# A change to a kernel

A Trainium2 kernel in raw Bass. Each change is traced through the code before it is run; then its result is given, and at the end why.

## The inputs

From the reference program:

~~~python
D_MODEL = 1024
BATCH = 1
SEQ = 1024
DEPTH = 1
DEC_BATCH = 8
DEC_SEQ = 1
PAST_LEN = 1024
PAGE_SIZE = 128
NSA_HEADS = 8
NSA_KV_HEADS = 2
HEAD_DIM = 64
NSA_GROUP = NSA_HEADS // NSA_KV_HEADS
NSA_WIDTH = NSA_HEADS * HEAD_DIM
KV_WIDTH = NSA_KV_HEADS * HEAD_DIM
CMP_BLOCK = 32
SLC_BLOCK = 64
SLC_TOPN = 16
WINDOW = 512
QUERY_BLOCK = 128
ATTN_SCALE = HEAD_DIM ** -0.5
RET_HEADS = 8
RET_KDIM = 64
RET_VDIM = 64
RET_WIDTH = RET_HEADS * RET_VDIM
RET_CHUNK = 128
ROPE_BASE = 10000.0
REL_BUCKETS = 32
REL_MAX_DIST = 1024
EPS = 1e-6
MIX_WIDTH = NSA_WIDTH + RET_WIDTH
SPLIT_WIDTHS = (NSA_WIDTH, KV_WIDTH, KV_WIDTH, KV_WIDTH, KV_WIDTH, KV_WIDTH, KV_WIDTH,
                3 * NSA_HEADS, NSA_WIDTH, RET_HEADS * RET_KDIM, RET_HEADS * RET_KDIM, RET_WIDTH, RET_WIDTH)
IN_WIDTH = sum(SPLIT_WIDTHS)
SPLIT_POINTS = tuple(int(v) for v in np.cumsum(SPLIT_WIDTHS)[:-1])
kernel_name = 'hybrid_nsa_retention_step'
_drawn_inputs = setup_inputs
def setup_inputs(seed: int = 0) -> dict:
    key = jax.random.key(seed)
    ks = jax.random.split(key, 24)
    n_pages = PAST_LEN // PAGE_SIZE
    n_phys = (DEC_BATCH * n_pages * 5) // 4
    win_buf = min(WINDOW, PAST_LEN)
    nrm = lambda k, shape, scale: jax.random.normal(k, shape, jnp.float32) * scale
    pool = (n_phys, PAGE_SIZE, NSA_KV_HEADS, HEAD_DIM)
    flat_in = CMP_BLOCK * HEAD_DIM
    return {
        'x_prompt': nrm(ks[0], (BATCH, SEQ, D_MODEL), 1.0),
        'x_sample': nrm(ks[1], (DEC_BATCH, DEC_SEQ, D_MODEL), 1.0),
        'cache_cmp_k': nrm(ks[2], pool, 1.0),
        'cache_cmp_v': nrm(ks[3], pool, 1.0),
        'cache_slc_k': nrm(ks[4], pool, 1.0),
        'cache_slc_v': nrm(ks[5], pool, 1.0),
        'cache_win_k': nrm(ks[6], (DEC_BATCH, win_buf, NSA_KV_HEADS, HEAD_DIM), 1.0),
        'cache_win_v': nrm(ks[7], (DEC_BATCH, win_buf, NSA_KV_HEADS, HEAD_DIM), 1.0),
        'state_ret': nrm(ks[8], (DEC_BATCH, RET_HEADS, RET_KDIM, RET_VDIM), 1.0),
        'page_table': jax.random.permutation(ks[9], n_phys)[:DEC_BATCH * n_pages].reshape(DEC_BATCH, n_pages).astype(jnp.int32),
        'norm_g': 1.0 + nrm(ks[10], (D_MODEL,), 0.02),
        'w_in': nrm(ks[11], (D_MODEL, IN_WIDTH), D_MODEL ** -0.5),
        'q_norm_g': 1.0 + nrm(ks[12], (HEAD_DIM,), 0.02),
        'k_norm_g': 1.0 + nrm(ks[13], (HEAD_DIM,), 0.02),
        'cmp_pe_k': nrm(ks[14], (CMP_BLOCK, HEAD_DIM), 0.1),
        'cmp_w1_k': nrm(ks[15], (flat_in, HEAD_DIM), flat_in ** -0.5),
        'cmp_w2_k': nrm(ks[16], (HEAD_DIM, HEAD_DIM), HEAD_DIM ** -0.5),
        'cmp_pe_v': nrm(ks[17], (CMP_BLOCK, HEAD_DIM), 0.1),
        'cmp_w1_v': nrm(ks[18], (flat_in, HEAD_DIM), flat_in ** -0.5),
        'cmp_w2_v': nrm(ks[19], (HEAD_DIM, HEAD_DIM), HEAD_DIM ** -0.5),
        'rel_bias': nrm(ks[20], (REL_BUCKETS, NSA_HEADS), 0.5),
        'ret_gn_g': 1.0 + nrm(ks[21], (RET_WIDTH,), 0.02),
        'w_out': nrm(ks[22], (MIX_WIDTH, D_MODEL), MIX_WIDTH ** -0.5),
    }
def setup_inputs(seed=0):
    import zlib
    import numpy as np
    out = dict(_drawn_inputs(seed))
    spreads = {}
    factors = {'cache_slc_k': 6.616,
     'cache_slc_v': 5.36,
     'q_norm_g': 8.0,
     'k_norm_g': 2.808,
     'cmp_pe_k': 8.0,
     'cmp_pe_v': 6.726,
     'rel_bias': 2.704,
     'ret_gn_g': 7.542}
    for name, (base, spread) in spreads.items():
        noise = np.random.default_rng([zlib.crc32(name.encode()), seed]).standard_normal(out[name].shape)
        drawn = base * np.exp(spread * noise) if base else spread * noise
        out[name] = jnp.asarray(drawn.astype(out[name].dtype))
    for name, factor in factors.items():
        out[name] = (out[name] * factor).astype(out[name].dtype)
    return out
~~~

## The kernel

This version passes the check below. Parts that the changes do not touch are left out, as marked.

~~~python
import math
from contextlib import ExitStack
import numpy as np
import concourse.bass as bass
from concourse import mybir
from concourse.alu_op_type import AluOpType as ALU
ACT = mybir.ActivationFunctionType
AX = mybir.AxisListType.X
F32 = mybir.dt.float32
F32R = mybir.dt.float32r
I32 = mybir.dt.int32
P = 128
D = 1024
T = 1024
TT = T // P
NT = TT + 1
B = 8
ROWS = T + B
KT = D // P
H, HKV, G, HD = 8, 2, 4, 64
KVW = HKV * HD
PAGES = 8
N_PHYS = 80
WIN = 512
EPS = 1e-6
MASK = -1e30
FLOOR = -1e29
C_Q, C_KV, C_WG, C_ZN, C_QR, C_KR, C_VR, C_ZR = 0, 512, 1024, 1304, 1816, 2328, 2840, 3352
GROUPS = [("qr", C_QR, 512), ("kr", C_KR, 512), ("vr", C_VR, 512), ("zr", C_ZR, 512),
          ("zn", C_ZN, 512), ("wg", C_WG, 280), ("kv", C_KV, 512), ("q", C_Q, 512)]
KIND = [g[0] for g in GROUPS]
NG = len(GROUPS)
CB = 32
NBP = T // CB
# ... lines 35 to 41 left out
L_SAMPLE = L_SLC + L_SWIN + L_SCMP + 1
L_TABLE = O_NEW + 32
# ... lines 44 to 48 left out
def view(ap, *dims):
    return bass.AP(ap.tensor, ap.offset, [list(ap.ap[0])] + [list(d) for d in dims])
def dram(ap, offset, *dims):
    return bass.AP(ap.tensor, ap.offset + offset, [list(d) for d in dims])
def f32(ap):
    return ap.bitcast(F32)
class Chain:
    def __init__(self, engine, semaphore):
        self.engine, self.semaphore, self.n = engine, semaphore, 0
    def step(self, instruction):
        self.n += 1
        instruction.then_inc(self.semaphore, 1)
        return self.n
    def sync(self, n=None):
        self.engine.wait_ge(self.semaphore, n or self.n)
class Memory:
    def __init__(self, nc, at):
        self.nc, self.at = nc, at
    def put(self, name, shape, dtype=F32):
        size = (4 * int(np.prod(shape[1:])) + 31) // 32 * 32
        tensor = self.nc.alloc_sbuf_tensor_at(name, list(shape), dtype, offset=self.at)
        self.at += size
        return tensor
class Shared:
    def __init__(self, nc):
        self.nc, self.semaphores = nc, []
    def semaphore(self, name):
        self.semaphores.append(self.nc.alloc_semaphore(name=name))
# ... lines 77 to 84 left out
    s.ident = m.put("ident", [P, P])
    s.small = m.put("small", [P, S_WIDTH])
    s.gates = m.put("gates", [P, NT, 24])
# ... lines 88 to 91 left out
    m.at = 16512 + 3 * 1024
    s.kh = m.put("k_high", [P, 2, HKV, T], F32R)
    s.k_region = 16512 + 3 * 1024
    s.kl = m.put("k_low", [P, 2, HKV, T], F32R)
    s.v_region = m.at
    s.v = m.put("v_nat", [P, 2, TT, KVW])
    s.rq_region = m.at
    s.qs = m.put("q_stack", [P, H, T], F32R)
    m.at = s.rq_region
# ... lines 101 to 104 left out
    s.x_region = m.at
# ... lines 106 to 112 left out
    s.st = m.put("stage", [P, 2, 512])
# ... lines 114 to 123 left out
    hot = m.put("one_hot", [33, L_TABLE])
    tab = m.put("bias_table", [H, L_TABLE])
    with ExitStack() as ctx:
        sem = s.semaphore
# ... lines 128 to 130 left out
        norm_ready, turned, high_ready, low_ready = (
            sem("norm_ready"), sem("turned"), sem("high_ready"), sem("low_ready"))
# ... lines 133 to 181 left out
            def high(t):
                n = rows_of(t)
                for half in range(2):
                    i = 2 * t + half
                    act.wait_ge(turned, i + 1)
                    nc.scalar.activation(s.xh[:, 4 * half:4 * half + 4, P * t:P * t + n],
                                         view(s.ps[:, i % 4, 0:1], [P, 4], [1, n]), ACT.Copy).then_inc(high_ready, 1)
# ... lines 189 to 212 left out
            def low(t):
                n = rows_of(t)
                for half in range(2):
                    i = 2 * t + half
                    dve.wait_ge(high_ready, i + 1)
                    cols = (slice(None), slice(4 * half, 4 * half + 4), slice(P * t, P * t + n))
                    nc.vector.tensor_tensor(s.xl[cols], view(s.ps[:, i % 4, 0:1], [P, 4], [1, n]), f32(s.xh[cols]),
                                            ALU.subtract).then_inc(low_ready, 1)
                if t < N_HOT:
                    dve.wait_ge(tab_out, t + 1)
                    w = min(512, L_TABLE - 512 * t)
                    nc.vector.tensor_copy(tab[:, 512 * t:512 * t + w], s.ps[0:H, 6 + t % 2, 0:w]).then_inc(tab_kept, 1)
# ... lines 225 to 265 left out
def project(nc, s, io):
# ... lines 267 to 282 left out
    m.at = s.k_region
    last = Memory(nc, s.st_region + 4096 + 2048 + 256)
# ... lines 285 to 296 left out
    with ExitStack() as ctx:
        sem = s.semaphore
# ... lines 299 to 310 left out
        silu, y_ready, gates_raw = sem("silu_ready"), sem("y_ready"), sem("gates_raw")
# ... lines 312 to 485 left out
            def high(bank, to, scale=1.0):
                nc.scalar.activation(to, bank, ACT.Copy, scale=scale).then_inc(k_high, 1)
# ... lines 488 to 533 left out
        def _(dve):
# ... lines 535 to 629 left out
            def post(i):
# ... lines 631 to 633 left out
                if kind in ("wg", "kv"):
# ... lines 635 to 643 left out
                    if t < TT:
                        bank = view(s.ps[:, 3 if kind == "wg" else 4, :], [P, 2], [1, P])
# ... lines 646 to 649 left out
                if kind == "q":
                    for half in range(2):
                        dve.wait_ge(k_high, hi + half + 1)
                        if t < TT:
                            to = s.qs[HD:P, 4 * half:4 * half + 4, cols]
# ... lines 655 to 661 left out
            for g in range(NG):
                for t in range(NT):
# ... lines 664 to 673 left out
                    if KIND[g] == "vr":
# ... lines 675 to 679 left out
                        if t >= 1:
# ... lines 681 to 683 left out
                            for e in range(2):
                                at = slice(HD * e, HD * e + HD)
                                ins = nc.vector.tensor_tensor(state[at, e:H:2, :], faded[at, e:H:2, :],
# ... lines 687 to 696 left out
        def _(pe):
            def proj(i):
# ... lines 699 to 702 left out
                for k in range(KT):
# ... lines 704 to 709 left out
                    ins = nc.tensor.matmul(out, s.xl[:, k, rows], s.wh[:, k, 0:w], start=False, stop=(k == KT - 1))
# ... lines 711 to 757 left out
            def post(i):
                kind, t = kind_of(i), i % NT
                n = rows_of(t)
                st = s.st[0:n, i % 2, :]
                one = s.ident[0:n, 0:n]
# ... lines 763 to 809 left out
def retention_norm(nc, s, dve, own, cen, n, bank, out_sem, out_value, free_sem, free_value, cen_ready, gn_sq, gn_mean):
    heads = lambda ap: view(ap, [HD, H], [1, HD])
# ... lines 812 to 833 left out
    s.d_region = m.at
def compress(nc, s, io):
# ... lines 836 to 854 left out
    with ExitStack() as ctx:
        sem = s.semaphore
# ... lines 857 to 859 left out
        turned, evacuated, first_out, prompt_out, silu_out = sem("c_turned"), sem("c_evacuated"), sem("c_first_out"), sem("c_prompt_out"), sem("c_silu")
# ... lines 861 to 865 left out
        OUT_BANK = [6, 7, 5]
        tiles = [(P * j, P) for j in range(2)] + [(NBS, NBP)]
        def load_pages(engine, u, some, loaded=raw_in):
# ... lines 869 to 871 left out
            if u >= SLOTS:
                engine.wait_ge(turned, 2 * (u - SLOTS + 1))
# ... lines 874 to 878 left out
        def _(sp):
# ... lines 880 to 897 left out
        def _(pool):
# ... lines 899 to 911 left out
        def _(act):
            own = Chain(act, a_steps)
            for kv in range(2):
# ... lines 915 to 919 left out
                if kv == 0:
                    nc.scalar.activation(hid[:, :, NBS:NBS + NBP], view(s.ps[:, 5, 0:1], [NBP, 2], [1, NBP]), ACT.Silu).then_inc(silu_out, 1)
                for j, (_, n) in enumerate(tiles):
# ... lines 923 to 927 left out
                    elif j < 2:
                        nc.scalar.activation(cvs0[:, j, :], s.ps[:, OUT_BANK[j], 0:KVW], ACT.Copy).then_inc(value_kept, 1)
                    else:
                        act.wait_ge(zeroed, 3)
                        for g in range(G):
                            for h in range(HKV):
                                ins = nc.scalar.activation(cvd[NBP * g:NBP * g + NBP, h, g, :], s.ps[0:NBP, OUT_BANK[2], HD * h:HD * h + HD], ACT.Copy)
                                own.step(ins)
                        own.sync()
                        act.sem_inc(value_kept, 1)
                if kv == 0:
                    act.wait_ge(key_turned, 3)
                    nc.scalar.activation(ckh[:], view(s.ps[:, 3, 0:1], [P, HKV], [1, NBP]), ACT.Copy).then_inc(key_high, 1)
# ... lines 941 to 945 left out
        def _(dve):
            own = Chain(dve, v_steps)
            dve.wait_ge(codes_in, 16 * 5)
            def norm_keys():
                for j, (_, n) in enumerate(tiles):
                    bank = s.ps[0:n, OUT_BANK[j], :]
# ... lines 952 to 957 left out
                    nc.vector.tensor_scalar(stat[0:n, 4:6], stat[0:n, 0:2], 1.0 / HD, EPS, ALU.mult, ALU.add).then_inc(meaned, 1)
# ... lines 959 to 970 left out
                    dve.sem_inc(normed, 1)
# ... lines 972 to 974 left out
            for kv in range(2):
                for b in range(B):
# ... lines 977 to 979 left out
                    for half in range(2):
                        i = 2 * u + half
                        dve.wait_ge(turned, i + 1)
                        nc.vector.tensor_tensor(view(kcs[:, 0, NBP * b + 16 * half:NBP * b + 16 * half + 1], [1, 16], [NBS, CB]),
                                                view(s.ps[:, i % 3, 0:1], [CB, 16], [1, CB]),
                                                view(pet[:, kv, 0:1], [0, 16], [1, CB]), ALU.add).then_inc(evacuated, 1)
# ... lines 986 to 989 left out
            own.step(nc.vector.tensor_tensor(s.ck_l[:], view(s.ps[:, 3, 0:1], [P, HKV], [1, NBP]), f32(ckh[:]), ALU.subtract))
# ... lines 991 to 995 left out
        def _(pe):
            def turn(u):
                pe.wait_ge(raw_in[u % SLOTS], 16 * (PAGES - len(POOL_PAGES)) * (u // SLOTS + 1))
                pe.wait_ge(raw_in_pool[u % SLOTS], 16 * len(POOL_PAGES) * (u // SLOTS + 1))
                for half in range(2):
# ... lines 1001 to 1003 left out
                    for j in range(4):
                        last = nc.tensor.transpose(s.ps[:, i % 3, P * j:P * j + P], raw[:, u % SLOTS, 4 * half + j, :], s.ident[:])
                    last.then_inc(turned, 1)
            def second(kv):
                for j, (c0, n) in enumerate(tiles):
                    pe.wait_ge(silu_out, (1 if j < 2 else 2) if kv == 0 else 3)
                    nc.tensor.matmul(s.ps[0:n, OUT_BANK[j], 0:KVW], hid[:, kv, c0:c0 + n], w2[:, kv, :], start=True, stop=True).then_inc(second_out, 1)
            def turn_keys(j):
# ... lines 1012 to 1014 left out
                if j < 2:
                    nc.tensor.transpose(s.ps[:, 3, 0:P], nat[:], s.ident[:]).then_inc(key_turned, 1)
                else:
                    pe.wait_ge(key_kept, 2)
                    for h in range(HKV):
                        last = nc.tensor.transpose(s.ps[:, 3, P * h:P * h + NBP], dup[0:NBP, h, :, :].rearrange("p a d -> p (a d)"), s.ident[0:NBP, 0:NBP])
                    last.then_inc(key_turned, 1)
            def first(kv, half):
                cols = slice(NBS // 2 * half, NBS // 2 * (half + 1))
# ... lines 1024 to 1027 left out
            for kv in range(2):
                for b in range(B):
                    turn(B * kv + b)
                    if b == 4:
                        if kv == 0:
                            pe.wait_ge(consts_in, 16 * 8)
                            for j in range(2):
                                for i in range(CB):
                                    last = nc.tensor.matmul(s.ps[:, 5, NBP * j:NBP * j + NBP], w1[:, j, i, :], s.kct[:, j, CB * i:CB * i + NBP],
# ... lines 1037 to 1039 left out
                            pe.wait_ge(silu_out, 2)
                        first(kv, 0)
                    if kv == 1 and b == 1:
                        for j in range(2):
                            turn_keys(j)
                        turn_keys(2)
                if kv == 1:
                    pe.wait_ge(silu_out, 2)
                    pe.wait_ge(normed, 3)
                first(kv, 1)
# ... lines 1050 to 1123 stand in the diff
        block = ctx.enter_context(nc.Block())
        @block.sync
        def _(sp):
            sp.dma_start(relx[0:32, :], io["rel_bias"]).then_inc(small_in, 16)
            sp.dma_start(hot[:], io["c_hot_cmp"]).then_inc(small_in, 16)
            rows = lambda h, first: io["skew"][bass.ds(h, 1), first:first + P * L_FULL].rearrange("a (p c) -> (a p) c", c=L_FULL)
            with sp.Fori(0, H) as h:
# ... lines 1131 to 1137 stand in the diff
                sp.dma_start(zt[:, t % 2, :], io["zn"][P * t:P * t + P, :]).then_inc(z_in[t % 2], 16)
                if t >= 1:
                    sp.wait_ge(y_ready, t)
                    sp.dma_start(io["y"][P * (t - 1):P * t, 0:512], yt[:, (t - 1) % 2, :]).then_inc(y_out[(t - 1) % 2], 16)
            sp.wait_ge(y_ready, TT)
            sp.dma_start(io["y"][T - P:T, 0:512], yt[:, (TT - 1) % 2, :]).then_inc(y_out[(TT - 1) % 2], 16)
            for b in range(2):
                sp.wait_ge(y_out[b], 16 * TT // 2)
        @block.gpsimd
        def _(pool):
# ... lines 1148 to 1175 stand in the diff
            def exp(u):
                t, br, h, n = units[u]
                if br == "c":
# ... lines 1179 to 1210 stand in the diff
                    exp(i - 1)
# ... lines 1212 to 1224 stand in the diff
            own = Chain(dve, v_steps)
            step, sync, tt, ts = own.step, own.sync, nc.vector.tensor_tensor, nc.vector.tensor_scalar
# ... lines 1227 to 1318 stand in the diff
                    bias(i)
                if i >= 2 and units[i - 2][1] == "c":
# ... lines 1321 to 1337 stand in the diff
                    pe.wait_ge(biased, u - 1)
                q = lambda h: s.qs[:, h, P * t:P * t + P]
                b0 = 2 * (u % 2)
                if br == "c":
                    for h in range(H):
                        out = s.ps[:, b0, NBP * h:NBP * h + NBP]
                        nc.tensor.matmul(out, q(h), s.ck_h[:, h // G, :], start=True, stop=False)
                        last = nc.tensor.matmul(out, q(h), s.ck_l[:, h // G, :], start=False, stop=True)
# ... lines 1346 to 1404 stand in the diff
                    score(i)
                upto = due[i] if i < n_u else n_k + tail
                for k in range(done, upto):
                    if k < n_k:
                        turn(k)
                    if 0 <= k - LW < n_k:
                        weigh(k - LW)
                    gi = out_of(k - LB)
                    if gi is not None:
                        give_back(gi)
                done = upto
def finish(nc, s, io):
    a = Memory(nc, s.k_region)
# ... lines 1418 to 1420 left out
    ktr = a.put("keys_turned", [P, 2, T + WIN])
    assert a.at <= s.kct_region
    v_last = Memory(nc, ktr_at).put("values_last", [P, PAGES + 4, KVW])
    m = Memory(nc, s.d_region)
# ... lines 1425 to 1428 left out
    vs = Memory(nc, raw_at).put("values", [P, 5, PAGES + 4, KVW])
    kraw = m.put("keys_raw", [P, 2, PAGES + 4, P])
    yt = m.put("y_rows_in", [P, 2, D])
# ... lines 1432 to 1436 left out
    bias = m.put("bias_sample", [R_, L_SAMPLE])
    so = Memory(nc, m.at).put("s_out", [2, B * 4 * HD])
    sc = m.put("logits", [R_, max(T + B + WIN + B, B * 4 * HD)])
    pc = m.put("p_compressed", [R_, 4, NBP])
# ... lines 1441 to 1443 left out
    groups = m.put("group_sum", [R_, R_])
# ... lines 1445 to 1449 left out
    ptc = m.put("pt_compressed", [P, 2, G, H])
# ... lines 1451 to 1460 left out
    N1, W0 = T, T + B
    LAST = 2 * TT
    ring = [(("y", 0, half), False) for half in range(2)]
# ... lines 1464 to 1474 left out
    turn_of = {key: r for r, (key, _) in enumerate(ring)}
    taken_by = lambda r: sum(1 for q in range(r + 1) if ring[q][1] == ring[r][1])
    bank = lambda *key: s.ps[:, 4 + turn_of[key] % 2, :]
    with ExitStack() as ctx:
        sem = s.semaphore
# ... lines 1480 to 1488 left out
        turned, taken_v, taken_a, scored = sem("d_turned"), sem("d_taken_v"), sem("d_taken_a"), sem("d_scored")
# ... lines 1490 to 1503 left out
        def load_keys(engine, b, some, done):
            if b >= 2:
                engine.wait_ge(turned, turn_of["k", b - 2, 2] + 1)
# ... lines 1507 to 1509 left out
        def load_window_values(engine, b):
            to = vs[:, b, PAGES:PAGES + 4, :] if b < 5 else kraw[:, b - 5, PAGES:PAGES + 4, :] if b < 7 else v_last[:, PAGES:PAGES + 4, :]
            engine.dma_start(to, wins[1][b].rearrange("(a t) c -> t a c", t=P)).then_inc(v_in[b], 16)
        @block.sync
        def _(sp):
# ... lines 1515 to 1517 left out
            def load_y(t):
                if t >= 2:
                    sp.wait_ge(turned, turn_of["y", t - 2, 1] + 1)
                sp.dma_start(yt[:, t % 2, :], io["y"][P * t:P * t + P, :]).then_inc(y_in[t % 2], 16)
# ... lines 1522 to 1526 left out
            def store(t):
                sp.wait_ge(added, 2 * (t + 1))
                to = io["yp"][P * t:P * t + P, :] if t < TT else io["ys"]
                sp.dma_start(to, out[0:rows_of(t), t % 2, :]).then_inc(stored[t % 2], 16)
            sp.dma_start(pages[:], io["page_table"].rearrange("(a b) p -> a (b p)", a=1)).then_inc(page_in, 16)
            load_y(0)
            sp.dma_start(dram(io["scratch"], 0, [24, B], [1, 24]), s.gates[0:B, TT, :]).then_inc(gates_out, 16)
# ... lines 1534 to 1539 left out
            sp.dma_start(groups[:], io["c_group"]).then_inc(small_in, 16)
# ... lines 1541 to 1544 left out
            for t in range(TT):
# ... lines 1546 to 1549 left out
                if t == 0:
                    for r in range(B):
                        sp.dma_start(bias[H * r:H * r + H, :], io["table"][:, O_SLC:O_SLC + L_SAMPLE]).then_inc(bias_in, 16)
# ... lines 1553 to 1562 left out
                if t == 4:
                    load_values(sp, 5, range(PAGES))
                    load_window_values(sp, 5)
                    sp.dma_start(ys[:, 1, :], io["zn"][T:ROWS, :]).then_inc(ys_in, 16)
# ... lines 1567 to 1577 left out
        def _(pool):
            nc.gpsimd.memset(qb[:], 0.0).then_inc(zero_c, 1)
            nc.gpsimd.memset(ptc[:], 0.0).then_inc(zero_c, 1)
# ... lines 1581 to 1589 left out
            pool.dma_start(yr[:, 1, :], io["y"][T:ROWS, 512:1024]).then_inc(r_in, 16)
# ... lines 1591 to 1613 left out
        def _(act):
# ... lines 1615 to 1618 left out
            def split_w(g, k):
                act.wait_ge(w_in[k], 16 * (g + 1))
                nc.scalar.activation(wh[:, k, 512 * g:512 * g + 512], raw[:, k, :], ACT.Copy).then_inc(w_high, 1)
# ... lines 1622 to 1626 left out
            def high(t):
                n = rows_of(t)
                if t >= 2:
                    act.wait_ge(projected, 2 * (t - 1))
                for half in range(2):
                    act.wait_ge(turned, turn_of["y", t, half] + 1)
                    nc.scalar.activation(yh[:, t % 2, 4 * half:4 * half + 4, 0:n],
                                         view(bank("y", t, half)[:, 0:1], [P, 4], [1, n]), ACT.Copy).then_inc(y_high, 1)
# ... lines 1635 to 1652 left out
            for i in range(LAST):
# ... lines 1654 to 1666 left out
                if i in (5, 6, 8, 9, 10, 11):
                    b, part = {5: (4, 0), 6: (4, 1), 8: (6, 0), 9: (6, 1), 10: (7, 0), 11: (7, 1)}[i]
# ... lines 1669 to 1676 left out
        def _(dve):
            own = Chain(dve, v_steps)
            step, sync, tt, ts = own.step, own.sync, nc.vector.tensor_tensor, nc.vector.tensor_scalar
# ... lines 1680 to 1689 left out
            def low(t):
                n = rows_of(t)
                for half in range(2):
                    dve.wait_ge(y_high, 2 * t + half + 1)
                    cols = (slice(None), t % 2, slice(4 * half, 4 * half + 4), slice(0, n))
                    tt(yl[cols], view(bank("y", t, half)[:, 0:1], [P, 4], [1, n]), f32(yh[cols]), ALU.subtract).then_inc(taken_v, 1)
            def add(i):
# ... lines 1697 to 1726 left out
            def retained_norm():
                heads = lambda ap: view(ap, [HD, H], [1, HD])
# ... lines 1729 to 1804 left out
            def weights_turned():
# ... lines 1806 to 1872 left out
            def claim(*key):
                r = turn_of[key]
                if r >= 2:
                    pe.wait_ge(taken_a if ring[r - 2][1] else taken_v, taken_by(r - 2))
                return bank(*key)
# ... lines 1878 to 1989 left out
    with nc.psum_tensor("ps", [P, 8, 512], F32) as ps:
        s.ps = ps
# ... lines 1992 to 2008 left out
    half = HD // 2
# ... lines 2010 to 2017 left out
    scale = HD ** -0.5
# ... lines 2019 to 2034 left out
    masked = dist < 0
# ... lines 2036 to 2085 left out
~~~

## The check

Each version is built for the chip and then run in the instruction-level simulator with its race detector on. The run must end, and the outputs must be finite and agree with the reference within bounds. A version can fail by a data race, a semaphore race, a deadlock, NaN or inf, wrong values, a read of memory that it has not written, or a refusal by the build. The simulator fills memory that was never written with NaN and refuses most reads of bytes that still belong to an earlier tile.

## Change 1, to the kernel above

~~~diff
--- before.py
+++ after.py
@@ -1050,74 +1050,76 @@
                 second(kv)
 R_ = B * H
 def attend_prompt(nc, s, io):
-    RL, RP = 8, 3
+    RP, BANKS = 3, (4, 5, 7)
     m = Memory(nc, s.x_region)
+    lf = m.put("full_logits", [P, H, T])
     full = m.put("bias_full", [P, H, T])
-    wide = m.put("bias_window", [P, H, WIN + P])
     short = m.put("bias_short", [P, H, 2 * NBP])
-    lg = m.put("unit_logits", [P, RL, T])
+    lw = m.put("window_logits", [P, H, WIN + P])
     lc = m.put("block_logits", [P, H * NBP])
-    ph = m.put("weights_high", [P, RP, 512], F32R)
-    pl = m.put("weights_low", [P, RP, 512], F32R)
+    pt = m.put("weights_turned", [P, RP, HKV, 512])
     ptc = m.put("block_weights", [P, H * NBP])
     ot = m.put("out_turned", [P, 2, 512])
-    vhl = m.put("v_split", [P, 2, TT, HKV, 2, HD], F32R)
-    mix = Memory(nc, s.d_region).put("branch_mix", [P, G, HD])
-    st = m.put("a_stats", [P, 96])
+    part = m.put("branch_out", [P, 2, 512])
+    yt = m.put("y_tile", [P, 2, 512])
+    zt = m.put("z_tile", [P, 2, 512])
+    st = m.put("a_stats", [P, 128])
     relx = m.put("rel_bias_masked2", [33, H])
+    one = m.put("ident_rounded", [P, P], F32R)
+    edge = m.put("edge_mask", [P, P])
+    edge_r = m.put("edge_mask_rounded", [P, P], F32R)
     assert m.at <= 229368, m.at
-    hot = Memory(nc, s.x_region + 4 * H * T + 4 * H * (WIN + P) + 4 * H * 2 * NBP).put("one_hot2", [33, NBP * P])
-    nt = Memory(nc, s.rq_region + 4 * H * T).put("out_halves", [P, 2, G, 2, HD])
-    reuse = Memory(nc, s.v_region)
-    yt = reuse.put("y_tile", [P, 2, 512])
-    zt = reuse.put("z_tile", [P, 2, 512])
+    hot = Memory(nc, s.x_region).put("one_hot2", [33, NBP * P])
     units, groups, items, due = [], [], [], []
     for t in range(TT):
         for br in ("f", "w"):
             n = t + 1 if br == "f" else min(t, WIN // P) + 1
-            for kv in range(HKV):
-                gi = len(groups)
-                if br == "f" and kv == 0:
-                    units.append((t, "c", 0, 2))
-                    due.append(len(items))
-                before = len(items)
-                if gi:
-                    items += [(gi - 1, b) for b in range(groups[gi - 1][4])]
-                    if (gi - 1) % 4 == 0:
-                        items.append((gi - 1, "c"))
-                fresh = len(items) - before
-                first_unit = len(units)
-                units += [(t, br, h, n) for h in range(G * kv, G * kv + G)]
-                due += [before, before + -(-fresh // 3), before + -(-2 * fresh // 3), before + fresh]
-                groups.append((t, br, kv, first_unit, n))
+            gi = len(groups)
+            if br == "f":
+                units.append((t, "c", 0, 2))
+                due.append(len(items))
+            before = len(items)
+            if gi:
+                items += [(gi - 1, b) for b in range(groups[gi - 1][3])]
+                if groups[gi - 1][1] == "f":
+                    items.append((gi - 1, "c"))
+            fresh = len(items) - before
+            first_unit = len(units)
+            units += [(t, br, h, n) for h in range(H)]
+            due += [before + -(-fresh * max(0, j - 1) // (H - 2)) for j in range(H)]
+            groups.append((t, br, first_unit, n))
     n_u, n_g = len(units), len(groups)
-    items += [(n_g - 1, b) for b in range(groups[-1][4])]
+    items += [(n_g - 1, b) for b in range(groups[-1][3])]
     n_k = len(items)
     due += [n_k]
-    head_unit = [0]
-    for unit in units:
-        head_unit.append(head_unit[-1] + (unit[1] != "c"))
     items_to = [max(k for k, it in enumerate(items) if it[0] == gi and it[1] != "c") + 1 for gi in range(n_g)]
-    c_item = [next(k for k, it in enumerate(items) if it == (4 * t, "c")) for t in range(TT)]
-    highs_before = [0]
-    for it in items:
-        highs_before.append(highs_before[-1] + (it[1] != "c"))
+    c_item = [next(k for k, it in enumerate(items) if it == (2 * t, "c")) for t in range(TT)]
     out_of = lambda k: items[k][0] if 0 <= k < n_k and items[k][1] != "c" and k + 1 == items_to[items[k][0]] else None
-    bank_uses = lambda gi: gi + gi // 4 + 2
     LW, LO, LB, LS = 2, 2, 4, 5
     HALF = T // 2
-    S_MIN, S_C, S_SCALE, S_SUM = 0, 16, 72, 80
+    S_MIN, S_C, S_SUMS, S_SCALE, S_SUM = 0, 16, 48, 64, 80
     tail = LS + 1
+    ring = []
+    for k in range(n_k + tail):
+        if k < n_k:
+            ring += [((k, "c"), False)] if items[k][1] == "c" else [((k, 0), True), ((k, 1), False)]
+        if 0 <= k - LW < n_k and items[k - LW][1] == "c":
+            ring.append(((k - LW, "sum"), False))
+        if out_of(k - LB) is not None:
+            ring.append(((k - LB, "out"), False))
+    turn_of = {key: r for r, (key, _) in enumerate(ring)}
+    taken_by = lambda r: sum(1 for q in range(r + 1) if ring[q][1] == ring[r][1])
+    last_of = lambda gi: items_to[gi] - 1
+    bank = lambda *key: s.ps[:, BANKS[turn_of[key] % 3], :]
+    turned_to = lambda *key: sum(1 for q in range(turn_of[key] + 1) if ring[q][0][1] != "sum")
     with ExitStack() as ctx:
         sem = s.semaphore
         small_in, near_in, short_out, short_kept = sem("a_small_in"), sem("near_in"), sem("short_out"), sem("short_kept")
-        far_in, wide_ready = sem("far_in"), sem("wide_ready")
+        far_in, edge_set, edge_kept = sem("far_in"), sem("edge_set"), sem("edge_kept")
         z_in = [sem(f"z_in{b}") for b in range(2)]
-        v_high, v_low = sem("v_high"), sem("v_low")
         scored, biased, exped, c_ready = sem("scored"), sem("biased"), sem("exped"), sem("c_ready")
-        turned, high_kept, low_kept = sem("a_turned"), sem("a_high_kept"), sem("a_low_kept")
-        weighed, out_kept, returned, bank_used = sem("weighed"), sem("a_out_kept"), sem("a_returned"), sem("a_bank_used")
-        mixed, scaled = sem("a_mixed"), sem("a_scaled")
+        turned, taken_a, taken_v = sem("a_turned"), sem("a_taken_a"), sem("a_taken_v")
+        weighed, out_kept, scaled, parted = sem("weighed"), sem("a_out_kept"), sem("a_scaled"), sem("a_parted")
         y_added, y_ready = sem("a_y_added"), sem("a_y_ready")
         y_out = [sem(f"a_y_out{b}") for b in range(2)]
         v_steps = sem("a_v_steps")
@@ -1131,7 +1133,6 @@
                 sp.dma_start(full[:, bass.ds(h, 1), HALF:T].rearrange("p a c -> p (a c)"), rows(h, P - 1 + HALF)[:, 0:HALF]).then_inc(near_in, 16)
             with sp.Fori(0, H) as h:
                 sp.dma_start(full[:, bass.ds(h, 1), 0:HALF].rearrange("p a c -> p (a c)"), rows(h, P - 1)[:, 0:HALF]).then_inc(far_in, 16)
-            sp.wait_ge(v_low, 1)
             for t in range(TT):
                 if t >= 2:
                     sp.wait_ge(y_ready, t - 1)
@@ -1148,28 +1149,19 @@
             nc.gpsimd.memset(relx[32:33, :], MASK).then_inc(short_kept, 1)
             pool.wait_ge(short_kept, 1)
             nc.gpsimd.memset(short[:], MASK).then_inc(short_kept, 1)
-            pool.wait_ge(short_kept, 2)
-            pool.wait_ge(near_in, 16 * H)
-            pool.wait_ge(far_in, 16 * H)
-            nc.gpsimd.tensor_copy(wide[:], full[:, :, T - WIN - P:T]).then_inc(wide_ready, 1)
-            pool.wait_ge(wide_ready, 1)
-            nc.gpsimd.affine_select(out=wide[:, :, 0:P], in_=wide[:, :, 0:P], compare_op=ALU.is_gt, fill=MASK, base=0,
-                                    pattern=[[0, H], [1, P]], channel_multiplier=-1).then_inc(wide_ready, 1)
-            pool.wait_ge(wide_ready, 2)
-            for gi, (t, br, kv, _, _) in enumerate(groups):
-                y = view(yt[:, t % 2, 256 * kv:256 * kv + 1], [HD, G], [1, HD])
-                pool.wait_ge(bank_used, bank_uses(gi))
-                nc.gpsimd.tensor_tensor(mix[:], nt[:, gi % 2, :, 0, :], nt[:, gi % 2, :, 1, :], ALU.add).then_inc(mixed, 1)
-                pool.wait_ge(mixed, 2 * gi + 1)
-                pool.wait_ge(scaled, gi + 1)
-                r = S_SCALE + G * (gi % 2)
-                nc.gpsimd.tensor_tensor(mix[:], mix[:], view(st[:, r:r + 1], [1, G], [0, HD]), ALU.mult).then_inc(mixed, 1)
-                pool.wait_ge(mixed, 2 * gi + 2)
-                nc.gpsimd.tensor_tensor(y, y, mix[:], ALU.add).then_inc(y_added, 1)
+            nc.gpsimd.memset(edge[:], 0.0).then_inc(edge_set, 1)
+            pool.wait_ge(edge_set, 1)
+            nc.gpsimd.affine_select(out=edge[:], in_=edge[:], compare_op=ALU.is_gt, fill=MASK, base=0,
+                                    pattern=[[1, P]], channel_multiplier=-1).then_inc(edge_set, 1)
+            pool.wait_ge(edge_set, 2)
+            for gi, (t, br, _, _) in enumerate(groups):
+                y = yt[:, t % 2, :]
+                pool.wait_ge(parted, 3 * t + (2 if br == "f" else 3))
+                nc.gpsimd.tensor_tensor(y, y, part[:, gi % 2, :], ALU.add).then_inc(y_added, 1)
                 pool.wait_ge(y_added, gi + 1)
-                if gi % 4 == 3:
+                if br == "w":
                     pool.wait_ge(z_in[t % 2], 16 * (t // 2 + 1))
-                    nc.gpsimd.tensor_tensor(yt[:, t % 2, :], yt[:, t % 2, :], zt[:, t % 2, :], ALU.mult).then_inc(y_ready, 1)
+                    nc.gpsimd.tensor_tensor(y, y, zt[:, t % 2, :], ALU.mult).then_inc(y_ready, 1)
                     pool.wait_ge(y_ready, t + 1)
         @block.scalar
         def _(act):
@@ -1179,32 +1171,29 @@
                     act.wait_ge(c_ready, t + 1)
                     nc.scalar.activation(lc[:], lc[:], ACT.Exp, scale=-1.0).then_inc(exped, 1)
                 else:
-                    slot = head_unit[u] % RL
-                    at = S_C + 2 * H * (t % 2) + (0 if br == "f" else H) + h
+                    j = 0 if br == "f" else 1
+                    lg = lf if br == "f" else lw
+                    at = S_C + 2 * H * (t % 2) + H * j + h
                     act.wait_ge(biased, u + 1)
-                    if t >= 2 and h % G == 0:
-                        act.wait_ge(scaled, head_unit[u] // G - 7)
-                    nc.scalar.activation(lg[:, slot, 0:P * n], lg[:, slot, 0:P * n], ACT.Exp, scale=-1.0,
-                                         bias=st[:, S_MIN + slot:S_MIN + slot + 1], accum_out=st[:, at:at + 1]).then_inc(exped, 1)
-            def high(k):
+                    if t >= 2 and h == 0:
+                        act.wait_ge(scaled, 2 * (t - 2) + j + 1)
+                    nc.scalar.activation(lg[:, h, 0:P * n], lg[:, h, 0:P * n], ACT.Exp, scale=-1.0,
+                                         bias=st[:, S_MIN + H * j + h:S_MIN + H * j + h + 1], accum_out=st[:, at:at + 1]).then_inc(exped, 1)
+            def keep(k):
                 if items[k][1] == "c":
                     return
-                act.wait_ge(turned, k + 1)
+                act.wait_ge(turned, turned_to(k, 0))
                 if k >= RP:
                     act.wait_ge(weighed, k - RP + 1)
-                nc.scalar.activation(ph[:, k % RP, :], s.ps[:, 4 + k % 2, :], ACT.Copy).then_inc(high_kept, 1)
+                nc.scalar.activation(pt[:, k % RP, 0, :], bank(k, 0), ACT.Copy).then_inc(taken_a, 1)
             def keep_out(gi):
                 act.wait_ge(weighed, items_to[gi])
                 if gi >= 2:
-                    act.wait_ge(returned, gi - 1)
+                    act.wait_ge(turned, turned_to(last_of(gi - 2), "out"))
                 nc.scalar.activation(ot[:, gi % 2, :], s.ps[:, 6, :], ACT.Copy).then_inc(out_kept, 1)
-            def keep_halves(gi):
-                act.wait_ge(returned, gi + 1)
-                if gi >= 2:
-                    act.wait_ge(y_added, gi - 1)
-                nc.scalar.activation(nt[:, gi % 2, :, :, :].rearrange("p g a d -> p (g a d)"), s.ps[:, 7, :], ACT.Copy).then_inc(bank_used, 1)
-            nc.scalar.activation(vhl[:, :, :, :, 0, :].rearrange("p j b h d -> p (j b) h d"),
-                                 s.v[:].rearrange("p j b (h d) -> p (j b) h d", h=HKV), ACT.Copy).then_inc(v_high, 1)
+            nc.scalar.activation(one[:], s.ident[:], ACT.Copy).then_inc(edge_kept, 1)
+            act.wait_ge(edge_set, 2)
+            nc.scalar.activation(edge_r[:], edge[:], ACT.Copy).then_inc(edge_kept, 1)
             done = 0
             for i in range(n_u + 1):
                 if i >= 1:
@@ -1212,13 +1201,10 @@
                 upto = due[i] if i < n_u else n_k + tail
                 for k in range(done, upto):
                     if k < n_k:
-                        high(k)
+                        keep(k)
                     gi = out_of(k - LO)
                     if gi is not None:
                         keep_out(gi)
-                    gi = out_of(k - LS)
-                    if gi is not None:
-                        keep_halves(gi)
                 done = upto
         @block.vector
         def _(dve):
@@ -1227,92 +1213,92 @@
             blocks = lambda ap: view(ap, [NBP, H], [1, NBP])
             heads = lambda ap: view(ap, [HD, H], [1, HD])
             per_head = lambda c, n: view(st[:, c:c + 1], [1, n], [0, HD])
-            gate = lambda t, j, n=H: view(s.gates[:, t, j:j + 1], [3, n])
+            gate = lambda t, j: view(s.gates[:, t, j:j + 1], [3, H])
             def bias(u):
                 t, br, h, n = units[u]
                 dve.wait_ge(scored, u + 1)
                 pair = s.ps[:, 2 * (u % 2):2 * (u % 2) + 2, :].rearrange("p a c -> p (a c)")
                 if br == "c":
                     if t >= 1:
-                        dve.wait_ge(turned, c_item[t - 1] + 1)
+                        dve.wait_ge(turned, turned_to(c_item[t - 1], "c"))
                     v0 = 4 * (TT - 1 - t)
                     l = lc[:]
                     step(nc.vector.scalar_tensor_tensor(blocks(l), blocks(pair), -1.0, view(short[:, 0, v0:v0 + 1], [2 * NBP, H], [1, NBP]),
                                                         ALU.mult, ALU.subtract))
                     sync()
                     dve.sem_inc(biased, 1)
-                    step(nc.vector.tensor_reduce(st[:, 48:56], blocks(l), AX, ALU.min))
+                    step(nc.vector.tensor_reduce(st[:, S_SUMS:S_SUMS + 8], blocks(l), AX, ALU.min))
                     sync()
-                    step(ts(st[:, 56:64], st[:, 48:56], -FLOOR, None, ALU.min))
+                    step(ts(st[:, S_SUMS + 8:S_SUMS + 16], st[:, S_SUMS:S_SUMS + 8], -FLOOR, None, ALU.min))
                     sync()
-                    tt(blocks(l), blocks(l), view(st[:, 56:57], [1, H], [0, NBP]), ALU.subtract).then_inc(c_ready, 1)
+                    tt(blocks(l), blocks(l), view(st[:, S_SUMS + 8:S_SUMS + 9], [1, H], [0, NBP]), ALU.subtract).then_inc(c_ready, 1)
                 else:
-                    v = head_unit[u]
-                    slot = v % RL
-                    if v >= RL:
-                        dve.wait_ge(turned, items_to[v // G - 2])
-                    if P * t == HALF and h == 0:
-                        if br == "f":
-                            dve.wait_ge(far_in, 16 * H)
-                        else:
-                            dve.wait_ge(wide_ready, 2)
-                    strip = full[:, h, T - P * n:T] if br == "f" or P * n <= WIN else wide[:, h, :]
-                    nc.vector.tensor_tensor_reduce(out=lg[:, slot, 0:P * n], in0=pair[:, 0:P * n], in1=strip, scale=-1.0, scalar=-FLOOR,
-                                                   op0=ALU.add, op1=ALU.min, accum_out=st[:, S_MIN + slot:S_MIN + slot + 1]).then_inc(biased, 1)
+                    j = 0 if br == "f" else 1
+                    lg = lf if br == "f" else lw
+                    if t >= 1 and h == 0:
+                        dve.wait_ge(turned, turned_to(last_of(2 * (t - 1) + j), 1))
+                    if P * t == HALF and h == 0 and br == "f":
+                        dve.wait_ge(far_in, 16 * H)
+                    nc.vector.tensor_tensor_reduce(out=lg[:, h, 0:P * n], in0=pair[:, 0:P * n], in1=full[:, h, T - P * n:T], scale=-1.0, scalar=-FLOOR,
+                                                   op0=ALU.add, op1=ALU.min, accum_out=st[:, S_MIN + H * j + h:S_MIN + H * j + h + 1]).then_inc(biased, 1)
             def c_sums(u):
                 t = units[u][0]
                 dve.wait_ge(exped, u + 1)
-                step(nc.vector.tensor_reduce(st[:, 48:56], blocks(lc[:]), AX, ALU.add))
-                sync()
-                step(ts(st[:, 48:56], st[:, 48:56], 1e-30, None, ALU.max))
-                sync()
-                step(nc.vector.reciprocal(st[:, 56:64], st[:, 48:56]))
+                step(nc.vector.tensor_reduce(st[:, S_SUMS:S_SUMS + 8], blocks(lc[:]), AX, ALU.add))
+                sync()
+                step(ts(st[:, S_SUMS:S_SUMS + 8], st[:, S_SUMS:S_SUMS + 8], 1e-30, None, ALU.max))
+                sync()
+                step(nc.vector.reciprocal(st[:, S_SUMS + 8:S_SUMS + 16], st[:, S_SUMS:S_SUMS + 8]))
                 sync()
                 r = S_SUM + H * (t % 2)
-                step(tt(st[:, r:r + H], st[:, 56:64], gate(t, 0), ALU.mult))
-                sync()
-            def low(k):
+                step(tt(st[:, r:r + H], st[:, S_SUMS + 8:S_SUMS + 16], gate(t, 0), ALU.mult))
+                sync()
+            def keep(k):
                 gi, b = items[k]
                 if b == "c":
-                    dve.wait_ge(turned, k + 1)
-                    if gi >= 4:
-                        dve.wait_ge(weighed, c_item[gi // 4 - 1] + 1)
-                    nc.vector.tensor_copy(ptc[:], s.ps[:, 4 + k % 2, 0:2 * P]).then_inc(low_kept, 1)
+                    dve.wait_ge(turned, turned_to(k, "c"))
+                    if gi >= 2:
+                        dve.wait_ge(weighed, c_item[gi // 2 - 1] + 1)
+                    nc.vector.tensor_copy(ptc[:], bank(k, "c")[:, 0:2 * P]).then_inc(taken_v, 1)
                     return
-                dve.wait_ge(high_kept, highs_before[k + 1])
+                dve.wait_ge(turned, turned_to(k, 1))
                 if k >= RP:
                     dve.wait_ge(weighed, k - RP + 1)
-                tt(pl[:, k % RP, :], s.ps[:, 4 + k % 2, :], f32(ph[:, k % RP, :]), ALU.subtract).then_inc(low_kept, 1)
+                nc.vector.tensor_copy(pt[:, k % RP, 1, :], bank(k, 1)).then_inc(taken_v, 1)
             def c_out(k):
-                t = items[k][0] // 4
+                t = items[k][0] // 2
                 dve.wait_ge(weighed, k + 1)
                 if t >= 2:
                     dve.wait_ge(y_out[t % 2], 16 * (t // 2))
-                tt(heads(yt[:, t % 2, :]), heads(s.ps[:, 7, :]), per_head(S_SUM + H * (t % 2), H), ALU.mult).then_inc(bank_used, 1)
-            def scale(gi):
-                t, br, kv, u0, _ = groups[gi]
+                step(tt(heads(yt[:, t % 2, :]), heads(bank(k, "sum")), per_head(S_SUM + H * (t % 2), H), ALU.mult))
+                sync()
+                dve.sem_inc(taken_v, 1)
+                dve.sem_inc(parted, 1)
+            def branch_out(gi):
+                t, br, u0, _ = groups[gi]
                 j = 0 if br == "f" else 1
-                c, r = S_C + 2 * H * (t % 2) + H * j + G * kv, S_SCALE + G * (gi % 2)
-                dve.wait_ge(exped, u0 + G)
+                c, r = S_C + 2 * H * (t % 2) + H * j, S_SCALE + H * (gi % 2)
+                dve.wait_ge(exped, u0 + H)
+                step(nc.vector.reciprocal(st[:, r:r + H], st[:, c:c + H]))
+                sync()
+                step(tt(st[:, r:r + H], st[:, r:r + H], gate(t, 1 + j), ALU.mult))
+                sync()
+                dve.sem_inc(scaled, 1)
+                dve.wait_ge(turned, turned_to(last_of(gi), "out"))
                 if gi >= 2:
                     dve.wait_ge(y_added, gi - 1)
-                step(nc.vector.reciprocal(st[:, r:r + G], st[:, c:c + G]))
-                sync()
-                tt(st[:, r:r + G], st[:, r:r + G], view(s.gates[:, t, 3 * G * kv + 1 + j:3 * G * kv + 2 + j], [3, G]), ALU.mult).then_inc(scaled, 1)
-            dve.wait_ge(v_high, 1)
-            for j in range(2):
-                ins = tt(vhl[:, j, :, :, 1, :], s.v[:, j, :, :].rearrange("p b (h d) -> p b h d", h=HKV), f32(vhl[:, j, :, :, 0, :]), ALU.subtract)
-                if j:
-                    ins.then_inc(v_low, 1)
-                else:
-                    step(ins)
+                by_head = lambda ap, g, kv, d: view(ap, [g, G], [kv, HKV], [d, HD])
+                step(tt(by_head(part[:, gi % 2, :], HD, G * HD, 1), by_head(bank(last_of(gi), "out"), P, HD, 1),
+                        by_head(st[:, r:r + 1], 1, G, 0), ALU.mult))
+                sync()
+                dve.sem_inc(taken_v, 1)
+                dve.sem_inc(parted, 1)
             dve.wait_ge(short_kept, 2)
             dve.wait_ge(short_out, 1)
             step(nc.vector.tensor_copy(short[:, :, 0:NBP], view(s.ps[:, 0, 0:1], [1, H], [H, NBP])))
             sync()
             dve.sem_inc(short_kept, 1)
             dve.wait_ge(near_in, 16 * H)
-            dve.wait_ge(v_low, 1)
             done = 0
             for i in range(n_u + 1):
                 if i < n_u:
@@ -1321,17 +1307,22 @@
                     c_sums(i - 2)
                 upto = due[i] if i < n_u else n_k + tail
                 for k in range(done, upto):
-                    if k < n_k:
-                        low(k)
                     gi = out_of(k - LS)
                     if gi is not None:
-                        scale(gi)
+                        branch_out(gi)
+                    if k < n_k:
+                        keep(k)
                     if 0 <= k - LW < n_k and items[k - LW][1] == "c":
                         c_out(k - LW)
                 done = upto
             dve.wait_ge(y_ready, TT)
         @block.tensor
         def _(pe):
+            def claim(*key):
+                r = turn_of[key]
+                if r >= 3:
+                    pe.wait_ge(taken_a if ring[r - 3][1] else taken_v, taken_by(r - 3))
+                return bank(*key)
             def score(u):
                 t, br, h, n = units[u]
                 if u >= 2:
@@ -1346,59 +1337,65 @@
                     last.then_inc(scored, 1)
                     return
                 j, k0 = (0, 0) if br == "f" else (1, P * (t + 1 - n))
+                masked = br == "w" and P * n > WIN
                 for c in range(0, P * n, 512):
                     w = min(512, P * n - c)
                     out = s.ps[:, b0 + c // 512, 0:w]
                     nc.tensor.matmul(out, q(h), s.kh[:, j, h // G, k0 + c:k0 + c + w], start=True, stop=False)
-                    last = nc.tensor.matmul(out, q(h), s.kl[:, j, h // G, k0 + c:k0 + c + w], start=False, stop=True)
+                    last = nc.tensor.matmul(out, q(h), s.kl[:, j, h // G, k0 + c:k0 + c + w], start=False, stop=not (masked and c == 0))
+                    if masked and c == 0:
+                        nc.tensor.matmul(out[:, 0:P], one[:], edge_r[:], start=False, stop=True)
                 last.then_inc(scored, 1)
             def turn(k):
                 gi, b = items[k]
-                t, br, kv, u0, n = groups[gi]
-                if k >= 2:
-                    pe.wait_ge(low_kept, k - 1)
+                t, br, u0, n = groups[gi]
                 if b == "c":
                     pe.wait_ge(exped, u0)
+                    to = claim(k, "c")
                     for half in range(2):
-                        last = nc.tensor.transpose(s.ps[:, 4 + k % 2, P * half:P * half + P], lc[:, P * half:P * half + P], s.ident[:])
+                        last = nc.tensor.transpose(to[:, P * half:P * half + P], lc[:, P * half:P * half + P], s.ident[:])
                     last.then_inc(turned, 1)
                     return
-                pe.wait_ge(exped, u0 + G)
-                for g in range(G):
-                    last = nc.tensor.transpose(s.ps[:, 4 + k % 2, P * g:P * g + P],
-                                               lg[:, (G * gi + g) % RL, P * b:P * b + P], s.ident[:])
-                last.then_inc(turned, 1)
+                pe.wait_ge(exped, u0 + H)
+                lg = lf if br == "f" else lw
+                for kv in range(HKV):
+                    to = claim(k, kv)
+                    for g in range(G):
+                        last = nc.tensor.transpose(to[:, P * g:P * g + P], lg[:, G * kv + g, P * b:P * b + P], s.ident[:])
+                    last.then_inc(turned, 1)
             def weigh(k):
                 gi, b = items[k]
-                t, br, kv, _, n = groups[gi]
-                pe.wait_ge(low_kept, k + 1)
+                t, br, _, n = groups[gi]
                 if b == "c":
-                    if gi >= 1:
-                        pe.wait_ge(bank_used, gi + t)
+                    pe.wait_ge(taken_v, taken_by(turn_of[k, "c"]))
+                    to = claim(k, "sum")
                     for h in range(HKV):
-                        last = nc.tensor.matmul(s.ps[:, 7, 256 * h:256 * h + 256], ptc[:, P * h:P * h + P],
+                        last = nc.tensor.matmul(to[:, 256 * h:256 * h + 256], ptc[:, P * h:P * h + P],
                                                 s.cv_bd[:, h, :, :].rearrange("p g d -> p (g d)"), start=True, stop=True)
                     last.then_inc(weighed, 1)
                     return
+                pe.wait_ge(taken_a, taken_by(turn_of[k, 0]))
+                pe.wait_ge(taken_v, taken_by(turn_of[k, 1]))
                 if b == 0 and gi >= 1:
                     pe.wait_ge(out_kept, gi)
                 j = 0 if br == "f" else 1
-                v = vhl[:, j, t + 1 - n + b, kv, :, :].rearrange("p a d -> p (a d)")
-                nc.tensor.matmul(s.ps[:, 6, :], v, ph[:, k % RP, :], start=(b == 0), stop=False)
-                nc.tensor.matmul(s.ps[:, 6, :], v, pl[:, k % RP, :], start=False, stop=(b == n - 1)).then_inc(weighed, 1)
+                for kv in range(HKV):
+                    at = slice(HD * kv, HD * kv + HD)
+                    last = nc.tensor.matmul(s.ps[at, 6, :], s.v[:, j, t + 1 - n + b, at], pt[:, k % RP, kv, :], start=(b == 0), stop=(b == n - 1))
+                last.then_inc(weighed, 1)
             def give_back(gi):
                 pe.wait_ge(out_kept, gi + 1)
-                pe.wait_ge(bank_used, bank_uses(gi) - 1)
+                to = claim(last_of(gi), "out")
                 for g in range(G):
-                    last = nc.tensor.transpose(s.ps[:, 7, P * g:P * g + P], ot[:, gi % 2, P * g:P * g + P], s.ident[:])
-                last.then_inc(returned, 1)
+                    last = nc.tensor.transpose(to[:, P * g:P * g + P], ot[:, gi % 2, P * g:P * g + P], s.ident[:])
+                last.then_inc(turned, 1)
             pe.wait_ge(small_in, 32)
             pe.wait_ge(short_kept, 2)
             for v in range(NBP):
                 last = nc.tensor.matmul(s.ps[:, 0, H * v:H * v + H], hot[:, P * v:P * v + P], relx[:], start=True, stop=True)
             last.then_inc(short_out, 1)
             pe.wait_ge(short_kept, 3)
-            pe.wait_ge(v_low, 1)
+            pe.wait_ge(edge_kept, 2)
             done = 0
             for i in range(n_u + 1):
                 if i < n_u:
~~~

### Trace

1. Hunks in order.
 - Layout: `lf`, `lw`, `pt`, `part`, `yt`, `zt`, `one`, `edge`, `edge_r` come in. `wide`, `lg`, `ph`, `pl`, `vhl`, `mix`, `nt` go. `hot` moves onto `lf`.
 - Groups lose their `kv` split, and `due` is respread over eight heads. A three-bank `ring` on banks 4, 5, 7 replaces `bank_uses`.
 - SP loses its `v_low` wait.
 - Pool builds `edge` and adds `part` into `yt`.
 - ACT exponentiates `lf`/`lw`, keeps half 0 of each turned block, and makes `one` and `edge_r`.
 - DVE keeps half 1 and gains `branch_out`; `c_out` now counts `parted`.
 - PE adds `claim`, the mask matmul and column-half matmuls into bank 6.

2. Space. New sum: 32768+32768+2048+20480+1024+12288+1024+4·4096+512+32+3·512 = 120864 bytes. The old sum, with `vhl` at 16384, was 123296. The new end is lower, so the assert holds. `st` needs 96 columns (S_MIN 0–15, S_C 16–47, S_SUMS 48–63, S_SCALE 64–79, S_SUM 80–95) of 128.

3. `hot` over `lf`: can a logit overwrite it while PE reads? `hot` takes 16384 bytes of the 32768. DVE runs `dve.wait_ge(short_out, 1)` before any `bias`, and `short_out` comes from PE's last `hot` matmul. ACT writes `lf` only after `biased`. Closed.

4. The removed `v_low` waits protected `yt`/`zt` lying on `s.v` and the split of v. Both tiles now have their own bytes, and `s.v` is read directly as F32 against F32 `pt`. The first `yt` writer is `c_out`, then Pool after `parted`.

5. Mask. `edge` is zeroed, then `is_gt` with c − p fills MASK where c ≤ p. For n=5 the distance is 512+p−c, so keeping c > p keeps distances below 512. `one.T @ edge_r` gives `edge` per query; both operands are F32R and 128×128. It joins the open group in the c=0 bank with `start=False`, where the `kh` matmul set the bits, so it adds. `scored` rides on the later c=512 matmul, and MATMULs complete in program order as the Trainium skill's TensorE page states. The logit becomes about +1e30 after `scale=-1.0`; exp of its negative is 0, with no inf. `edge_set` 2 and `edge_kept` 2 order Pool, ACT and PE.

6. `full` in the window: is the far half loaded? For t ≤ 3, P·n ≤ 512 uses only the near half. At t=4, n=5 starts at column 384. The `far_in` wait stands in the "f" unit of t=4, earlier on the same queue. Closed.

7. Items by hand: k0=(0,0), k1=(0,c), k2=(1,0), k3, k4=(2,·), k5=(2,c), k6, k7=(3,·). With j=0,1 giving `before` and j=7 giving `before+fresh`, group gi−1 is turned during units 2..7 of group gi. All its exps were issued by then, so `exped, u0 + H` can be met.

8. Ring against issue order. PE does turn(k), weigh(k−2), give_back(k−4), the order in which `ring` is built. `turned` skips "sum", which increments `weighed`. DVE at k takes the out of ring trip k−1, then (k,1) or c, then sum: ring order again. ACT takes only (k,0). Hence every `taken_by` count names the right entries.

9. Does `claim` deadlock? Near k5 the ring runs (4,0),(4,1),out0,c5,(6,0),(6,1),out1. c5 needs (4,0); (6,0) needs (4,1); (6,1) needs out0, taken at DVE trip 5; out1 needs c5. Each was issued on an earlier trip. Where trip k+1 has a third claim against the out of trip k, `branch_out` stands first in DVE trip k+1 and needs that out and otherwise only earlier work (`exped, u0 + H` and `y_added, gi - 1`). In the tail, out of n_k−1 is given at k=n_k+3 and taken at n_k+4, inside `tail`=6.

10. `taken_v` mixes instruction increments with `sem_inc`. Each `sem_inc` follows `sync()` on a later instruction of the same engine, and the skill's PSUM page calls VectorE's queue strict FIFO, so the earlier increment lands first.

11. Slot reuse. `pt` slot k%3 waits `weighed, k - RP + 1`, covering k−3. `ot` waits out of gi−2. `lf` at t waits (last_of(2(t−1)),1), whose items run during group 2t−1; `lw` follows one group later. That wait also implies the exps that read S_MIN are done. `ptc` waits the previous c's `weighed`.

12. S_C at t=2: ACT waits `scaled` ≥ 1, given by branch_out(0) on trip 5, issued by the end of group 3's units, before group 4's exp. For gi=1 it is trip 7, within group 4's units, before group 5. No cycle.

13. `parted` order. At t=0, c_out is trip 3, f trip 5, w trip 7. At t=1, w(0) is trip 7; c5's c_out is also trip 7, but `branch_out` comes first in the body. So counts run c, f, w per tile, matching `3 * t + (2 ... else 3)`. `part` reuse waits `y_added, gi - 1`, and `yt` reuse waits `y_out`.

14. Bank 6. Each kv writes 64 partitions, two whole quadrants, so its `start` on b=0 clears only its own half; the PSUM page gives the zero region as bank × quadrants. ACT reads after `weighed, items_to[gi]`, and the next group's b=0 waits `out_kept, gi`.

15. Layout of the result. After give_back, column P·g+64·kv+d holds head 4·kv+g. `by_head` steps are bank (128,64,1), part (64,256,1), st (1,4,0). They agree, and `gate(t, 1 + j)` steps 3 per head. Only one input is PSUM, so VectorE's rule holds. Each view has three free dimensions, which a tensor_tensor's 3-D patterns allow.

16. Weighing. No fault was met. The riskiest new access is the three-bank ring shared by two readers, closed by `pe.wait_ge(taken_a if ring[r - 3][1] else taken_v, taken_by(r - 3))` together with step 8's order. Remaining doubt lies in builder acceptance of the mixed column-half fp32 matmuls and in unseen lines. The forecast is a pass.

Verdict before the run: it passes the check (chance of passing: 80 in 100).

### Result

The version passed the check. It also gave the right result on a Trainium2 chip.

## Why change 1 passed

A near version failed with a data race:

~~~text
PsumBankConflict: PSUM bank conflict (core 0): DVE READ(ps) and the earlier PE WRITE(ps) both use PSUM bank 7, partitions 0-31, and nothing orders them: the earlier instruction is PE instruction #2772 and engine DVE is only synchronized with PE instructions through #2770.
Prior Instruction I-9393 :  PE Matmult out=[dt.float32@ps_set+3840:[[4096, 128], [1, 256]]] in=[dt.float32@cv_blocks_73_set+256:[[512, 128], [1, 256]], dt.float32@block_weights_7494_set+128:[[256, 128], [1, 128]]] start_tensor_calc=True stop_tensor_calc=True tile_size=(128, 128) tile_position=(0, 0)  update:S[weighed]++1
[cut]
~~~

From that version to this one:

~~~diff
--- before.py
+++ after.py
@@ -1308,9 +1308,9 @@
                 upto = due[i] if i < n_u else n_k + tail
                 for k in range(done, upto):
-                    if k < n_k:
-                        keep(k)
                     gi = out_of(k - LS)
                     if gi is not None:
                         branch_out(gi)
+                    if k < n_k:
+                        keep(k)
                     if 0 <= k - LW < n_k and items[k - LW][1] == "c":
                         c_out(k - LW)
~~~

The place most easily broken is the shared count `taken_v`. `claim` waits `taken_by(r - 3)`, which is a count and not a named reader. It is sound only if DVE frees its banks in `ring` order. This rule comes from the code.

`ring` places the "out" of PE trip k ahead of every entry of trip k+1. DVE reads that "out" one trip later (`LS` is `LB` + 1). `branch_out(gi)` therefore has to stand before `keep(k)`.

By hand, out of group 1 is entry 14 and the sum of item 5 is entry 17. Both fall on bank 7. Entry 17 waits for `taken_v` 10, the tenth DVE entry, which is entry 14. After DVE trip 6 the count is 9. In the passing order `branch_out(1)` makes the tenth increment, after its read and `sync()`.

In the near version `keep(7)` makes the tenth. PE may then write the sum into bank 7 while `branch_out(1)` has still to read it. The message fits: the PE matmul reads `block_weights` and writes the second half of bank 7, and a DVE read is unordered with it. The message as cut here does not name the DVE instruction or the tile. By elimination it is `branch_out`: `c_out` waits on `weighed` for that very matmul, and in either order the count that frees a bank read by `keep` is not reached before that `keep` has made its increment.

The trace in hindsight. The forecast was right. Step 8 decided it: "DVE at k takes the out of ring trip k−1, then (k,1) or c, then sum: ring order". Step 9 found the exposed case, a third claim of a trip against the previous trip's out, though it used it to rule out deadlock and not an early overwrite.

Recounted: 120864 and 123296 bytes, the ring around item 5, trips 3, 5 and 7, and the `by_head` strides all hold. The doubt in step 16 about the build accepting the column-half matmuls is settled by the pass. No step rested on left-out lines.

To carry over. When several kinds of reader free a shared PSUM ring through one counting semaphore, list the order in which the engine's loop body makes the increments and compare it with the ring order, especially for an entry that is read one trip after it is written.
